# A change to a kernel

A Trainium2 kernel in raw Bass. Each change is traced through the code before it is run; then its result is given, and at the end why.

## The inputs

From the reference program:

~~~python
D_MODEL = 2048
BATCH = 1
SEQ = 256
DEPTH = 2
GRID_W = 64
CTX_LEN = 256
N_MIXERS = 2
N_ATTN = (DEPTH + N_MIXERS - 1) // N_MIXERS
N_CONV = DEPTH // N_MIXERS
DIFF_HEADS = 8
HEAD_DIM = 128
V_HEAD_DIM = 2 * HEAD_DIM
QK_WIDTH = DIFF_HEADS * 2 * HEAD_DIM
V_WIDTH = DIFF_HEADS * V_HEAD_DIM
QKV_WIDTH = 2 * QK_WIDTH + V_WIDTH
ROPE_THETA = 10000.0
Q_BLOCK = 128
CONV_W = 3
D_FF = 5632
N_MOD = 6
EPS = 1e-6
kernel_name = "hybrid_diffattn_shortconv_dit_trunk"
_drawn_inputs = setup_inputs
def setup_inputs(seed: int = 0) -> dict:
    key = jax.random.key(seed)
    ks = jax.random.split(key, 24)
    f32 = jnp.float32
    nrm = lambda k, shape, s: jax.random.normal(k, shape, f32) * s
    d = D_MODEL
    return {
        "x": nrm(ks[0], (BATCH, SEQ, d), 1.0),
        "c": nrm(ks[1], (BATCH, d), 1.0),
        "ctx": nrm(ks[2], (BATCH, CTX_LEN, d), 1.0),
        "c_ctx": nrm(ks[3], (d,), 1.0),
        "w_ada": nrm(ks[4], (DEPTH, d, N_MOD * d), 0.5 * d ** -0.5),
        "b_ada": nrm(ks[5], (DEPTH, N_MOD * d), 0.02),
        "attn_w_qkv": nrm(ks[6], (N_ATTN, d, QKV_WIDTH), d ** -0.5),
        "attn_w_o": nrm(ks[7], (N_ATTN, V_WIDTH, d), V_WIDTH ** -0.5),
        "attn_lambda_q1": nrm(ks[8], (N_ATTN, HEAD_DIM), 0.1),
        "attn_lambda_k1": nrm(ks[9], (N_ATTN, HEAD_DIM), 0.1),
        "attn_lambda_q2": nrm(ks[10], (N_ATTN, HEAD_DIM), 0.1),
        "attn_lambda_k2": nrm(ks[11], (N_ATTN, HEAD_DIM), 0.1),
        "attn_subln_gain": 1.0 + nrm(ks[12], (N_ATTN, V_HEAD_DIM), 0.02),
        "sconv_w_in": nrm(ks[13], (N_CONV, d, 3 * d), d ** -0.5),
        "sconv_conv": nrm(ks[14], (N_CONV, CONV_W, d), CONV_W ** -0.5),
        "sconv_w_out": nrm(ks[15], (N_CONV, d, d), d ** -0.5),
        "ffn_w_up": nrm(ks[16], (DEPTH, d, 2 * D_FF), d ** -0.5),
        "ffn_conv": nrm(ks[17], (DEPTH, CONV_W, 2 * D_FF), CONV_W ** -0.5),
        "ffn_w_down": nrm(ks[18], (DEPTH, D_FF, d), D_FF ** -0.5),
        "final_gain": 1.0 + nrm(ks[19], (d,), 0.02),
    }
def setup_inputs(seed=0):
    import zlib
    import numpy as np
    out = dict(_drawn_inputs(seed))
    spreads = {}
    factors = {'attn_lambda_q1': 5.025,
     'attn_lambda_k1': 6.644,
     'attn_lambda_q2': 5.146,
     'attn_lambda_k2': 4.212,
     'attn_subln_gain': 8.0,
     'final_gain': 2.919}
    for name, (base, spread) in spreads.items():
        noise = np.random.default_rng([zlib.crc32(name.encode()), seed]).standard_normal(out[name].shape)
        drawn = base * np.exp(spread * noise) if base else spread * noise
        out[name] = __import__('jax').numpy.asarray(drawn.astype(out[name].dtype))
    for name, factor in factors.items():
        out[name] = (out[name] * factor).astype(out[name].dtype)
    return out
~~~

## The kernel

This version passes the check below. Parts that the changes do not touch are left out, as marked.

~~~python
import concourse.bass as bass
from concourse import mybir
from contextlib import ExitStack
import math
F32 = mybir.dt.float32
F32R = mybir.dt.float32r
ACT = mybir.ActivationFunctionType
ALU = mybir.AluOpType
AX_X = mybir.AxisListType.X
P = 128
D = 2048
T = 256
KT = D // P
HEADS = 8
QK = 2048
D_FF = 5632
FT = D_FF // P
GRID_W = 64
# ... lines 19 to 26 left out
ADA_COLS = 512
ADA_SLABS = 6 * D // ADA_COLS
ADA_FIRST = 2 * D // ADA_COLS
# ... lines 30 to 33 left out
UNITS, SLABS = {}, {}
_u, _s = V_UNITS, 0
for _name, (_slabs, _units) in PHASES.items():
    UNITS[_name], SLABS[_name] = _u, _s
    _u += _slabs * _units
    _s += _slabs
B0, B1, COND, FGAIN, SUBLN, LAMB = 0, 96, 192, 224, 240, 242
CONV = (246, 246 + 3 * 88 + 3 * 16)
SCONV = 246 + 3 * 88
VECS = 246 + 3 * 88 + 3 * 16 + 3 * 88
# ... lines 44 to 52 stand in the diff
def sums_at(u):
    return ((0,), (1,), (2, 3), (4,), (5,), (6,), (7,), ())[u]
def down_tiles(k):
    return (4 * k, 4) if k < 8 else (32 + 3 * (k - 8), 3)
def program(nc, x, c, ctx_in, c_ctx, w_ada, b_ada, w_qkv, w_o, lq1, lk1, lq2, lk2, subln, w_in, conv_in,
# ... lines 58 to 61 left out
    ada_w = [tiles(w_ada[l]) for l in range(2)]
# ... lines 63 to 65 left out
    with ExitStack() as scope:
        KB = 1024
        start = (nc.sbuf_base + 511) // 512 * 512
        at_x = start
        at_u = at_x + 32 * KB
# ... lines 71 to 77 left out
        def at(name, shape, dt, offset):
            return nc.alloc_sbuf_tensor_at(name, shape, dt, offset=offset)
# ... lines 80 to 99 left out
        ctx_tok = at("ctx_tok", [P, 2, D], F32, at_u + 16 * KB)
        xn_l = at("xn_l", [P, KT, T], F32, at_res)
        xn_c = at("xn_c", [P, KT, T], F32, at_u + 32 * KB)
        early_ring = at("early_ring", [P, 2, 2, ADA_COLS], F32, at_u + 80 * KB)
        early_sum = at("early_sum", [P, ADA_COLS], F32, at_x + 16 * KB)
        start_ring = at("start_ring", [P, 4, 2, ADA_COLS], F32, at_u + 48 * KB)
# ... lines 106 to 111 stand in the diff
        v_rows = at("v_rows", [P, 4, D], F32, at_u)
        k_t = at("k_t", [P, 2 * HEADS, 2 * T], F32, at_u + 32 * KB)
        cs = at("cs", [P, KT, 2 * T], F32R, at_u + 64 * KB)
        attn = at_u + 64 * KB
# ... lines 116 to 135 left out
        ones = little("ones", [P, P])
# ... lines 137 to 142 left out
        vec = little("vec", [P, VECS])
        cond = little("cond", [P, 2, KT])
# ... lines 145 to 162 left out
        ps = scope.enter_context(nc.psum_tensor("ps", [P, 8, 512], F32))
        sem = lambda name: scope.enter_context(nc.semaphore(name))
        vecs_loaded, ident_loaded, x_loaded, ctx_loaded = sem("vecs_loaded"), sem("ident_loaded"), sem("x_loaded"), sem("ctx_loaded")
        vec0_loaded, vec0_turned, vec0_made = sem("vec0_loaded"), sem("vec0_turned"), sem("vec0_made")
        first_full = [sem(f"first_full{n}") for n in range(16)]
        first_used = sem("first_used")
        early_full = [sem("early_full0"), sem("early_full1")]
        v_kept, v_added = sem("v_kept"), sem("v_added")
        rope_loaded = sem("rope_loaded")
        start_full = [sem(f"start_full{n}") for n in range(4)]
        start_used = sem("start_used")
        sums_full = [sem(f"sums_full{n}") for n in range(4)]
        start_step, start_reduced = sem("start_step"), sem("start_reduced")
        ones_made, vecs_turned, vecs_made, plus_one = sem("ones_made"), sem("vecs_turned"), sem("vecs_made"), sem("plus_one")
        cond_made, lam_multiplied, lam_summed, lam_exped, lam_part, lam_made = (
            sem("cond_made"), sem("lam_multiplied"), sem("lam_summed"), sem("lam_exped"), sem("lam_part"), sem("lam_made"))
        rows_squared, rows_var, rows_inv, rows_rstd, rows_normed = (
            sem("rows_squared"), sem("rows_var"), sem("rows_inv"), sem("rows_rstd"), sem("rows_normed"))
        xn_turned, xn_kept, ctx_kept = sem("xn_turned"), sem("xn_kept"), sem("ctx_kept")
        mod_copied, mod_turned, mod_made, h_made, h_hi = (
            sem("mod_copied"), sem("mod_turned"), sem("mod_made"), sem("h_made"), sem("h_hi"))
        raw_full = [sem(f"raw_full{n}") for n in range(RING)]
# ... lines 185 to 190 stand in the diff
        rot_made, rope_part, rope_done = sem("rot_made"), sem("rope_part"), sem("rope_done")
        taps_mid, taps_first, taps_done = sem("taps_mid"), sem("taps_first"), sem("taps_done")
        silu_made, gated, act_hi_made, act_made = sem("silu_made"), sem("gated"), sem("act_hi_made"), sem("act_made")
        gx_made, z_mul, z_hi_made, z_made = sem("gx_made"), sem("z_mul"), sem("z_hi_made"), sem("z_made")
        res_made, sq_made, sq_added = sem("res_made"), sem("sq_made"), sem("sq_added")
        var_made, inv_made, rstd_made, xm_made, xh_made, xh_hi = (
            sem("var_made"), sem("inv_made"), sem("rstd_made"), sem("xm_made"), sem("xh_made"), sem("xh_hi"))
        scores_made, max_made, neg_made, exp_done = sem("scores_made"), sem("max_made"), sem("neg_made"), sem("exp_done")
        sum_inv, lam_scaled, p1_scaled, a_made = sem("sum_inv"), sem("lam_scaled"), sem("p1_scaled"), sem("a_made")
        at_made, at_copied, o_made, o_copied, o_squared = (
            sem("at_made"), sem("at_copied"), sem("o_made"), sem("o_copied"), sem("o_squared"))
        o_var, o_inverted, o_root, o_normed, o_turned, o_gained, o_hi = (
            sem("o_var"), sem("o_inverted"), sem("o_root"), sem("o_normed"), sem("o_turned"), sem("o_gained"), sem("o_hi"))
        xt_turned, xt_kept, xt_loaded = sem("xt_turned"), sem("xt_kept"), sem("xt_loaded")
        fin_gained, fin_turned, fin_kept, fin_stored = sem("fin_gained"), sem("fin_turned"), sem("fin_kept"), sem("fin_stored")
        fin_scaled = [sem("fin_scaled0"), sem("fin_scaled1")]
        block = scope.enter_context(nc.Block())
        def wait(eng, s, n):
            if isinstance(n, int) and n <= 0:
                return
            eng.wait_ge(s, n)
        def first(i, h):
            return isinstance(i, int) and i == 0 and h == 0
        def loop(eng, n, body):
            body(0)
            if n > 1:
                with eng.Fori(1, n) as i:
                    body(i)
        def pair_loop(eng, body):
            body(0)
            body(1)
            with eng.Fori(2, 4) as i:
                body(i)
        def o_loop(eng, body):
            body(1)
# ... lines 226 to 237 stand in the diff
                return ada_w[0][:, 2 * q:2 * q + 2, col:col + ADA_COLS]
            def to_multiply(n):
                g, q = n // 8 + 1, n % 8
                wait(sp, start_used, n - 3)
                sp.dma_start(start_ring[:, n % 4, :, :], ada_rows(q, SH1 * P + g * ADA_COLS)).then_inc(start_full[n % 4], 16)
            def to_sum(n):
                g, q = n // 8 + 1, n % 8
                sp.wait_ge(start_step, 32 if n < 4 else 32 + 4 * (n - 3))
                sp.dma_start(sums_slot(n), ada_rows(q, SC1 * P + g * ADA_COLS)).then_inc(sums_full[n % 4], 16)
            def load(quad, slot, w, tile, n_tiles, col):
                wait(sp, lo_made, 4 * quad + slot - 3)
# ... lines 249 to 251 left out
            def v_unit(n):
                g, slab, k = n // 8, n % 8 // 2, n % 2
                wait(sp, lo_made, n - 3)
                sp.dma_start(wide[:, n % 4, :, :], qkv_w[:, 4 * g + 2 * k:4 * g + 2 * k + 2, slab * VSLAB + 2 * QK:(slab + 1) * VSLAB + 2 * QK]
                             ).then_inc(raw_full[n % 4], 16)
            for q in range(8):
                for b, col in enumerate((SC1, SH1)):
                    sp.dma_start(first_chunk(b, q), ada_rows(q, col * P)).then_inc(first_full[8 * b + q], 16)
# ... lines 260 to 310 left out
        def _(pool):
            nc.gpsimd.memset(ones[:, :], 1.0).then_inc(ones_made, 1)
# ... lines 313 to 322 left out
                          (r[0:88, 5 + n, :], rows(conv_ffn[1, n]))]
            for dst, src in loads:
                pool.dma_start(dst, src).then_inc(vecs_loaded, 16)
# ... lines 326 to 332 stand in the diff
                    wait(pool, ada_step, 16 * j + (2 * q + 2 - 2 * slots))
                    pool.dma_start(ada_slot(q % slots),
                                   ada_w[layer][:, 2 * q:2 * q + 2, bass.ds(col, ADA_COLS)]
                                   ).then_inc(ada_full[q % slots], 16)
            pool.wait_ge(first_used, 8)
            for j in range(ADA_WIDE[0]):
                for q in range(8):
                    wait(pool, ada_step, 16 * j + 2 * q - 2)
                    pool.dma_start(early_ring[:, q % 2, :, :],
                                   ada_w[0][:, 2 * q:2 * q + 2, (ADA_FIRST + j) * ADA_COLS:(ADA_FIRST + j + 1) * ADA_COLS]
                                   ).then_inc(early_full[q % 2], 16)
            wide_slab = lambda j: ada_slab(j, 0, j * ADA_COLS + ADA_FIRST * ADA_COLS, ADA_SLOTS_KV)
            wide_slab(ADA_WIDE[0])
            with pool.Fori(ADA_WIDE[0] + 1, ADA_WIDE[1]) as j:
# ... lines 347 to 356 stand in the diff
            rows = lambda v: v.rearrange("(t p) -> t p", p=P)
            se.dma_start(vec_rows[96:112, 0, :], rows(c[0])).then_inc(vec0_loaded, 16)
            se.dma_start(vec_rows[112:128, 0, :], rows(c_ctx)).then_inc(vec0_loaded, 16)
            se.dma_start(vec_rows[0:96, 0, :], rows(b_ada[0])).then_inc(vec0_loaded, 16)
            se.wait_ge(vec0_made, 1)
            nc.scalar.activation(cond[:, :, :], vec[:, COND:COND + 32].rearrange("p (c k) -> p c k", c=2), ACT.Silu).then_inc(cond_made, 1)
            for n, (loaded, tok) in enumerate(((x_loaded, x_tok), (ctx_loaded, ctx_tok))):
                se.wait_ge(loaded, 16)
                for t in range(2):
                    wait(se, rows_squared, 2 * n + t)
# ... lines 367 to 375 left out
            def copy_rows(g):
# ... lines 377 to 380 left out
                wait(se, mod_turned, g)
# ... lines 382 to 391 left out
            def hi(quad, slot, n_tiles=KU):
                se.wait_ge(raw_full[slot], 16 * quad + 16)
                wait(se, w_used, 4 * quad + slot - 3)
# ... lines 395 to 403 left out
            def keep_v(n):
                slab = n // 2
                se.wait_ge(w_used, n + 1)
                bank = task_bank(n)
                nc.scalar.activation(v_rows[:, 2 * (n % 2):2 * (n % 2) + 2, slab * VSLAB:(slab + 1) * VSLAB], ps[:, bank:bank + 2, :], ACT.Copy
                                     ).then_inc(v_kept, 1)
            for g in range(4):
                for u in range(8):
# ... lines 412 to 421 left out
                    if u == 7 and g < 3:
                        if g == 1:
                            se.wait_ge(ada_reduced, ADA_WIDE[0])
                        modulate(g + 1, 0)
                        modulate(g + 1, 1)
            def copy_a(phase, s, bank, dst, per_slab=4):
                if phase == "o" and isinstance(s, int) and s == 0:
                    se.wait_ge(w_used, UNITS["o"] + O_FIRST.index((0, 3)) + 1)
# ... lines 430 to 532 left out
            def square_o(h, parity):
                for t in range(2):
# ... lines 535 to 537 left out
                    nc.scalar.activation(o_square[:, :], o_rows[:, parity, t, :], ACT.Square,
                                         accum_out=o_sum[:, t, bass.ds(h, 1)]).then_inc(o_squared, 1)
            def root(h):
                se.wait_ge(o_inverted, h + 1)
                nc.scalar.activation(o_rstd[:, :, bass.ds(h, 1)], o_inv[:, :, bass.ds(h, 1)], ACT.Sqrt).then_inc(o_root, 1)
            def gain(h):
# ... lines 544 to 549 left out
                nc.scalar.activation(heads_out[:, bass.ds(2 * h, 2), 0:T], o_feat[:, :, :], ACT.Copy).then_inc(o_hi, 1)
# ... lines 551 to 577 left out
            def keep_x(*parts):
                if parts[0] == 0:
                    se.wait_ge(ada_step, 16 * ADA_WIDE[1])
# ... lines 581 to 604 left out
            se.wait_ge(ada_added, 12)
            def o_pair(i):
                for h in range(2):
                    for k in range(4):
                        hi(2 * i + (UNITS["o"] // 4 + h), k)
                        if isinstance(i, int) and h == 0 and k < 2:
                            res_point(k + 2, "o", 0, 0, RES["o"])
# ... lines 612 to 618 stand in the diff
                                hi(4 * i + (UNITS[phase] // 4 + 2 * p + h), k)
                                if first(i, p + h):
                                    tail(k)
                                elif h == 0:
                                    v_up_point(k, phase, 2 * i + (p - 1), 1)
                                else:
                                    g_point(k, phase, 2 * i + p, 0)
                                    if k == 1 and not first(i, p):
                                        up_hi(phase, 2 * i + (p - 1))
                up_loop(se, phase, four)
            def down(phase, up_phase):
# ... lines 630 to 640 left out
                                    keep_rows(2 * i + (h - 1), 1 - h)
                loop(se, 4, pair)
            def o_tail(k):
                res_point(k, "o", 7, 1, RES["o"])
# ... lines 645 to 651 stand in the diff
                    if k == 2:
                        wait(se, gx_made, j)
                        copy_a("sin", 3 * j, 2 * h, part_a[:, :, :])
                elif which == 1:
                    if k == 2:
                        wait(se, taps_done, j + TAPS["sin"])
                        copy_a("sin", 3 * j + 1, 2 * h, y[:, :, :])
                    if k == 3:
                        se.wait_ge(gx_made, j + 1)
                        wait(se, z_mul, j)
# ... lines 662 to 665 left out
                else:
                    if k == 2:
                        wait(se, z_made, j)
                        copy_a("sin", 3 * j + 2, 2 * h, part_c[:, :, :])
                    if k == 3:
                        se.wait_ge(z_mul, j + 1)
                        nc.scalar.activation(z[:, bass.ds(2 * j, 2), 0:T], part_c[:, :, :], ACT.Copy).then_inc(z_hi_made, 1)
            def sin_six(i):
                for n in range(6):
                    for k in range(4):
                        hi(6 * i + (UNITS["sin"] // 4 + n), k)
# ... lines 677 to 683 stand in the diff
                        else:
                            sin_point(k, 2 * i + n // 3, (n - 1) % 2, n % 3 - 1)
            pair_loop(se, sin_six)
            def so_pair(i):
# ... lines 688 to 694 stand in the diff
                        else:
                            res_point(k, "so", 2 * i + (h - 1), 1 - h, RES["so"])
            loop(se, 4, so_pair)
# ... lines 698 to 704 stand in the diff
            for k in range(4):
                res_point(k, "dn1", 7, 1, RES["dn1"], 12)
            nc.scalar.activation(row_rstd[:, 2:3], row_inv[:, 2:3], ACT.Sqrt)
            keep_rows(7, 1)
# ... lines 709 to 714 left out
        def _(ve):
# ... lines 716 to 727 left out
            nc.vector.tensor_copy(ctx_mod[:, :], vec[:, 0:32]).then_inc(plus_one, 1)
            def norm_rows(n, tok):
                of = slice(2 * n, 2 * n + 2)
                ve.wait_ge(rows_squared, 2 * n + 2)
                nc.vector.tensor_scalar(row_var[:, of], row_sum[:, of], 1.0 / D, EPS, ALU.mult, ALU.add).then_inc(rows_var, 1)
# ... lines 733 to 738 left out
            def turn_kept():
# ... lines 740 to 748 left out
                nc.vector.tensor_tensor(lam_prod[:, :], lam4[:, 0, :], lam4[:, 1, :], ALU.mult).then_inc(lam_multiplied, 1)
# ... lines 750 to 768 left out
            def start_chunk(g, q):
# ... lines 770 to 776 left out
                for t in (2 * q, 2 * q + 1):
                    for m in range(2):
                        w, scalar = rows[:, t % 2, :], cond[:, m, t:t + 1]
                        if t == 0:
                            wait(ve, start_reduced, g)
                            nc.vector.tensor_scalar(start_sum[:, m, :], w, scalar, None, ALU.mult).then_inc(start_step, 1)
                        else:
                            ve.wait_ge(start_step, 32 * g + 2 * t + m - 1)
                            nc.vector.scalar_tensor_tensor(out=start_sum[:, m, :], in0=w, scalar=scalar, in1=start_sum[:, m, :],
                                                           op0=ALU.mult, op1=ALU.add).then_inc(start_step, 1)
# ... lines 787 to 811 left out
            def add_v(n):
                slab = n % 8 // 2
                ve.wait_ge(w_used, n + 1)
                bank = task_bank(n)
                v = v_rows[:, 2 * (n % 2):2 * (n % 2) + 2, slab * VSLAB:(slab + 1) * VSLAB]
                wait(ve, v_added, n - 15)
                nc.vector.tensor_tensor(v, v, ps[:, bank:bank + 2, :], ALU.add).then_inc(v_added, 1)
            def ada_chunk(j, q, sums=ada_sum, buffers=1):
                if isinstance(j, int) and j < ADA_WIDE[0]:
                    ve.wait_ge(early_full[q % 2], 64 * j + 16 * (q // 2 + 1))
                    rows = early_ring[:, q % 2, :, :]
                elif buffers == 2:
                    slot = q % ADA_SLOTS_KV
                    ve.wait_ge(ada_full[slot], 32 * j + 16 * (q // ADA_SLOTS_KV + 1 - 2 * ADA_WIDE[0]))
                    rows = ada_slot(slot)
                else:
                    slot = q % ADA_SLOTS
                    ve.wait_ge(ada_full[slot], 64 * j + 16 * (q // ADA_SLOTS + 1 - 2 * ADA_WIDE[0] - 2 * ADA_WIDE[1]))
                    rows = ada_slot(slot)
                for b in range(2):
                    t = 2 * q + b
                    w, scalar = rows[:, b, :], cond[:, 0, t:t + 1]
                    if t == 0:
                        wait(ve, ada_reduced, j + (1 - buffers))
                        nc.vector.tensor_scalar(sums[:, :], w, scalar, None, ALU.mult).then_inc(ada_step, 1)
                    else:
# ... lines 838 to 846 stand in the diff
                    n = 8 * g + u
                    if n + 2 < V_UNITS:
                        lo((n + 2) // 4, (n + 2) % 4)
                    if n >= 10:
# ... lines 851 to 873 left out
            def ada_in_pair(phase, i, h, k):
                j = 2 * i + ADA_AT[phase]
                sums = (ada_sum, ada_sum_b)[h]
                ada_chunk(j + h, 2 * k, sums, 2)
                ada_chunk(j + h, 2 * k + 1, sums, 2)
                if k == 3:
                    ada_add(j + (h - 1))
            def ada_spread(j, n):
# ... lines 882 to 904 stand in the diff
            two = lambda t: t[:, :].unsqueeze(1).broadcast_to([P, 2, T])
            def rope(r, dst, n_slabs):
                if isinstance(r, int) and r == 0:
# ... lines 908 to 911 left out
                nc.vector.tensor_tensor(rot[:, :, :], rot[:, :, :], two(rope_sin), ALU.mult).then_inc(rope_part, 1)
                ve.wait_ge(rope_part, r + 1)
                nc.vector.tensor_tensor(dst, dst, rot[:, :, :], ALU.add).then_inc(rope_done, 1)
            def k_point(k, s, h):
                if k == 2:
                    kc = k_t[:, bass.ds(2 * s, 2), T:2 * T]
                    ve.wait_ge(ctx_copied, s + 1)
                    nc.vector.tensor_tensor(kc, kc, ps[:, 2:4, T:2 * T], ALU.add).then_inc(ctx_read, 1)
# ... lines 920 to 925 left out
            def res_point(k, phase, s, h, gate):
# ... lines 927 to 935 left out
                if k == 3 and not (isinstance(s, int) and s == 7):
                    n = s + RES[phase]
                    ve.wait_ge(sq_made, n + 1)
                    if isinstance(s, int) and s == 0:
                        nc.vector.tensor_copy(part_b[:, :, :], part_c[:, :, :]).then_inc(sq_added, 1)
                    else:
                        ve.wait_ge(sq_added, n)
                        nc.vector.tensor_tensor(part_b[:, :, :], part_b[:, :, :], part_c[:, :, :], ALU.add).then_inc(sq_added, 1)
            def norm_tail(n_norm):
                ve.wait_ge(sq_added, 8 * (n_norm + 1))
                nc.vector.tensor_scalar(part_c[:, 1, :], ps[:, 7, 0:T], 1.0 / D, EPS, ALU.mult, ALU.add).then_inc(var_made, 1)
# ... lines 947 to 950 left out
                def scaled(n):
                    v = xm[:, bass.ds(2 * n, 2), T:2 * T]
                    nc.vector.tensor_tensor(v, v, rstd, ALU.mult).then_inc(xm_made, 1)
# ... lines 954 to 1110 left out
            def o_pair(i):
                for h in range(2):
                    for k in range(4):
# ... lines 1114 to 1117 left out
                        if n % 3 == 0:
                            ada_chunk(ADA_AT["o"], n // 3)
                        if n == 23:
                            ada_add(ADA_AT["o"])
                        res_point(k, "o", 2 * i + (h - 1), 1 - h, B0 + G1)
# ... lines 1123 to 1129 stand in the diff
                                lo(4 * i + (UNITS[phase] // 4 + 2 * p + h), k)
                                if first(i, p + h):
                                    tail(k)
                                elif h == 0:
                                    v_up_point(k, phase, 2 * i + (p - 1), 1)
                                else:
                                    if not first(i, p):
                                        if k == 0:
                                            gate_pair(phase, 2 * i + (p - 1))
                                        if k == 1:
# ... lines 1140 to 1153 stand in the diff
                    for h in range(2):
# ... lines 1155 to 1161 stand in the diff
                                    gate_pair(up_phase, FT // 2 - 1)
                                if k == 5:
                                    low_pair(up_phase, FT // 2 - 1)
                            else:
# ... lines 1166 to 1173 left out
            def sin_point(k, j, h, which):
# ... lines 1175 to 1177 left out
                if which == 1:
                    if k == 2:
                        add_b(n, 2 * h, y[:, :, :])
                        ve.wait_ge(acc_read, n + 1)
                        nc.vector.tensor_tensor(y[:, :, :], y[:, :, :], part_a[:, :, :], ALU.mult).then_inc(gx_made, 1)
                    if k == 3:
                        taps("sin", j, 0, part_b)
                if which == 2:
                    if k == 2:
                        add_b(n, 2 * h, part_c[:, :, :])
                        ve.wait_ge(acc_read, n + 1)
                        ve.wait_ge(taps_done, j + (TAPS["sin"] + 1))
                        nc.vector.tensor_tensor(part_c[:, :, :], part_c[:, :, :], part_b[:, :, :], ALU.mult).then_inc(z_mul, 1)
# ... lines 1191 to 1194 left out
            def sin_six(i):
                for n in range(6):
                    for k in range(4):
                        lo(6 * i + (UNITS["sin"] // 4 + n), k)
                        if first(i, n):
                            res_point(k, "dn0", 7, 1, B0 + G2)
                            if k == 3:
                                norm_tail(1)
                        elif n % 3 == 0:
# ... lines 1204 to 1211 stand in the diff
                        lo(2 * i + (UNITS["so"] // 4 + h), k)
                        if first(i, h):
# ... lines 1214 to 1227 stand in the diff
                    norm_tail(2)
            up("up1", so_tail)
            down("dn1", "up1", B1 + G2, False)
            for k in range(4):
                res_point(k, "dn1", 7, 1, B1 + G2)
            ve.wait_ge(sq_added, 32)
# ... lines 1234 to 1240 left out
            nc.vector.tensor_scalar(out_tok[:, 0, :], out_tok[:, 0, :], row_rstd[:, 0:1], None, ALU.mult).then_inc(fin_scaled[0], 1)
        @block.tensor
        def _(pe):
            mm = nc.tensor.matmul
# ... lines 1245 to 1249 left out
            def turn_tokens(n, tok):
                pe.wait_ge(rows_normed, 2 * n + 2)
                for i in range(8):
                    if n == 0:
                        wait(pe, xn_kept, i - 1)
# ... lines 1255 to 1277 left out
            def make_mods(g):
                pe.wait_ge(mod_copied, g + 1)
                wait(pe, mod_made, 2 * g)
# ... lines 1281 to 1302 left out
            def v_half(n, g, slab, k):
                task, src = 8 * g + 2 * slab + n, (xs, cs)[n]
                bank, u = task_bank(task), 8 * g + 2 * slab + k
# ... lines 1306 to 1314 left out
                if n == 1:
                    last.then_inc(w_used, 1)
            def ada_reduce(j, sums=ada_sum, bank=6):
                pe.wait_ge(ada_step, 16 * j + 16)
                wait(pe, ada_added, j)
# ... lines 1320 to 1325 stand in the diff
                    task = 8 * g + 2 * slab + n
                    if slab == 0 and k == 0:
                        pe.wait_ge(xs_ready, 2 * g + n + 1)
                    if task == 2:
# ... lines 1330 to 1337 left out
                    if 8 * g + e == 4:
                        pe.wait_ge(lam_multiplied, 1)
                        mm(ps[:, 7, 16:18], ones[:, :], lam_prod[:, :], start=True, stop=True).then_inc(lam_summed, 1)
# ... lines 1341 to 1344 left out
                    if g < 3 and e == 12:
                        if g == 0:
                            pe.wait_ge(lam_exped, 1)
                        if g == 1:
                            pe.wait_ge(ada_added, 2)
# ... lines 1350 to 1352 left out
            def k_unit(i, h, k):
                pe.wait_ge(lo_made, 8 * i + (UNITS["k"] + 4 * h + k + 1))
# ... lines 1355 to 1365 left out
                last.then_inc(w_used, 1)
            def unit(quad, slot, bank, src, tile, n_tiles, is_first, is_last):
# ... lines 1368 to 1375 left out
                last.then_inc(w_used, 1)
            def sum_squares(n_norm):
                pe.wait_ge(sq_added, 8 * n_norm + 7)
# ... lines 1379 to 1383 left out
                last.then_inc(sq_added, 1)
            def k_pair(i):
                for h in range(2):
                    if first(i, h):
                        pe.wait_ge(v_added, 23)
                    else:
                        wait(pe, acc_read, 2 * i + (h - 1))
# ... lines 1391 to 1425 left out
            def attention_point(k, h, parity):
# ... lines 1427 to 1437 left out
                if k == 2:
                    if at(0):
                        wait(pe, o_gained, h - 1)
# ... lines 1441 to 1459 left out
            def turn_x(*parts):
                pe.wait_ge(xt_loaded, 16)
                for n in parts:
                    wait(pe, xt_kept, n - 1)
# ... lines 1464 to 1497 left out
            def narrow(phase, i, src, ready):
                for h in range(2):
                    if first(i, h - 1):
                        pe.wait_ge(acc_read, SLABS[phase])
                    elif not first(i, h):
                        pe.wait_ge(acc_read, 2 * i + (SLABS[phase] + h - 1))
                    for k in range(4):
# ... lines 1505 to 1520 stand in the diff
                            if first(i, g) or first(i, g - 1):
                                pe.wait_ge(acc_read, SLABS[phase])
                            else:
                                pe.wait_ge(acc_read, 4 * i + (SLABS[phase] + g - 1))
                            for k in range(4):
# ... lines 1526 to 1533 stand in the diff
                wait(pe, fin_kept, s - 1)
                for t in range(2):
                    for m in range(2):
# ... lines 1537 to 1558 left out
            def sin_six(i):
                for n in range(6):
                    if first(i, n) or first(i, n - 1):
                        pe.wait_ge(acc_read, SLABS["sin"])
                    else:
                        pe.wait_ge(acc_read, 6 * i + (SLABS["sin"] + n - 1))
                    for k in range(4):
# ... lines 1566 to 1582 stand in the diff
            pe.wait_ge(sq_made, 32)
            for t in range(2):
                for part in (part_b, part_c):
                    for m in range(2):
                        last = mm(ps[:, 6 + t, 0:1], part[:, m, P * t:P * t + P], ones[:, 0:1],
                                  start=(part is part_b and m == 0), stop=(part is part_c and m == 1))
            last.then_inc(sq_added, 1)
# ... lines 1590 to 1601 left out
def _rope_tables(np):
# ... lines 1603 to 1605 left out
    col = np.tile(np.arange(GRID_W, dtype=np.float32), T // GRID_W)
# ... lines 1607 to 1610 left out
def kernel(**inputs):
# ... lines 1612 to 1622 left out
    cos, sin = _rope_tables(_np)
# ... lines 1624 to 1630 left out
~~~

## The check

Each version is built for the chip and then run in the instruction-level simulator with its race detector on. The run must end, and the outputs must be finite and agree with the reference within bounds. A version can fail by a data race, a semaphore race, a deadlock, NaN or inf, wrong values, a read of memory that it has not written, or a refusal by the build. The simulator fills memory that was never written with NaN and refuses most reads of bytes that still belong to an earlier tile. The race detector takes semaphore waits and drains, with what follows from them, as order. Queue order serves between TensorE's matmuls and transposes, except in the row-tile case below; on another engine it does not order a compute instruction's write after an earlier compute instruction's read, whatever the distance. It also counts as data races, when nothing orders them, two engines on one PSUM bank and 32-partition quadrant, reads included; two matmuls from different row tiles of one tiling mode into one bank and quadrant; and two Pool instructions in which different Q7 cores both read or both write the same 16 partitions, the cores being counted from each operand's start partition. A wait on an engine's compute instruction covers its earlier compute instructions. Most reads of SBUF or PSUM bytes last written under another tensor's name are refused, padding included.

## Change 1, to the kernel above

~~~diff
--- before.py
+++ after.py
@@ -44,9 +44,11 @@
 SH1, SC1, G1, SH2, SC2, G2 = (16 * n for n in range(6))
 SC1_1, SH1_1, SC2_1, SH2_1 = 0, 16, 48, 64
 NORMS = ((B0 + SC2, B0 + SH2), (B1 + SC1_1, B1 + SH1_1), (B1 + SC2_1, B1 + SH2_1))
-ADA_AT = {"k": 4, "o": 12, "up0": 13, "dn0": 24, "sin": 28, "so": 34, "up1": 36}
+ADA_AT = {"k": 4, "o": 12, "up0": 13, "dn0": 16}
+BROAD_AT = {"up0": 0, "sin": 2, "up1": 4}
+BROAD_COLS = (SC1 * P, SH1 * P, SC2 * P, SH2 * P, G2 * P)
+BROAD_VECS = (B1 + SC1_1, B1 + SH1_1, B1 + SC2_1, B1 + SH2_1, B1 + G2)
 ADA_WIDE = (2, 12)
-ADA_UP = {"up0": 11, "up1": 4}
 O_FIRST = ((0, 0), (0, 1), (1, 0), (1, 1), (0, 2), (1, 2), (0, 3), (1, 3))
 def task_bank(n):
     return 2 * (n % 3)
@@ -106,6 +108,8 @@
         first_x = at("first_x", [P, 8, 2, ADA_COLS], F32, at_x)
         first_c = at("first_c", [P, 8, 2, ADA_COLS], F32, at_u + 64 * KB)
         vec_rows = at("vec_rows", [P, 8, P], F32, at_hi + 12 * KB)
+        broad_ring = at("broad_ring", [P, 2, D], F32, at_u + 64 * KB)
+        broad_sum = at("broad_sum", [P, D], F32, at_u + 80 * KB)
         mod_rows = at("mod_rows", [2, ADA_COLS], F32, at_ada + 4 * KB)
         start_sum = at("start_sum", [P, 2, ADA_COLS], F32, at_ada)
         squares = at("squares", [P, D], F32, at_lo)
@@ -185,6 +189,8 @@
         hi_made, lo_made, w_used = sem("hi_made"), sem("lo_made"), sem("w_used")
         ada_full = [sem(f"ada_full{n}") for n in range(ADA_SLOTS_KV)]
         ada_step, ada_reduced, ada_added = sem("ada_step"), sem("ada_reduced"), sem("ada_added")
+        broad_full = [sem("broad_full0"), sem("broad_full1")]
+        broad_step, broad_reduced, broad_added = sem("broad_step"), sem("broad_reduced"), sem("broad_added")
         a_copied, acc_read = sem("a_copied"), sem("acc_read")
         ctx_copied, ctx_read = sem("ctx_copied"), sem("ctx_read")
         xs_ready = sem("xs_ready")
@@ -226,12 +232,21 @@
             with eng.Fori(2, 4) as i:
                 body(i)
         def up_loop(eng, phase, body):
-            body(0, True)
-            with eng.Fori(1, ADA_UP[phase]) as i:
-                body(i, True)
-            if ADA_UP[phase] < FT // 4:
-                with eng.Fori(ADA_UP[phase], FT // 4) as i:
-                    body(i, False)
+            body(0)
+            if phase == "up0":
+                with eng.Fori(0, 2) as g:
+                    for third in range(3):
+                        body(3 * g + (third + 1), broad=(g, third))
+                with eng.Fori(7, 10) as i:
+                    body(i, ada=i + (ADA_AT["up0"] - 7))
+                body(10)
+            else:
+                for third in range(3):
+                    body(third + 1, broad=(BROAD_AT["up1"], third))
+                with eng.Fori(4, 11) as i:
+                    body(i)
+        def broad_at(n):
+            return next((t for t in range(16) if t * 5 // 2 == n), None)
         @block.sync
         def _(sp):
             def ada_rows(q, col):
@@ -326,7 +341,7 @@
             assert len(loads) == 21
             def ada_slab(j, layer, col, slots=ADA_SLOTS):
                 for q in range(8):
-                    if isinstance(j, int) and q == 0:
+                    if isinstance(j, int) and j == ADA_WIDE[0] and q == 0:
                         pool.wait_ge(xs_ready, 8)
                         pool.dma_start(rope_cos[:, :], rope_cos_in).then_inc(rope_loaded, 16)
                         pool.dma_start(rope_sin[:, :], rope_sin_in).then_inc(rope_loaded, 16)
@@ -347,10 +362,24 @@
                 wide_slab(j)
             pool.wait_ge(w_used, UNITS["o"])
             pool.dma_start(x_again[:, :, :], x_rows).then_inc(xt_loaded, 16)
-            for layer, first_slab, end, col in ((0, ADA_WIDE[1], 16, (ADA_FIRST + ADA_WIDE[1]) * ADA_COLS), (1, 16, 20, SC1 * P), (1, 20, 24, 0),
-                                                (1, 24, 28, G1 * P), (1, 28, 32, SC2 * P), (1, 32, 36, SH2 * P), (1, 36, 40, G2 * P)):
+            def broad_slab(b):
+                for t in range(16):
+                    wait(pool, broad_step, 16 * b + t - 1)
+                    pool.dma_start(broad_ring[:, t % 2, :], ada_w[1][:, t, BROAD_COLS[b]:BROAD_COLS[b] + D]).then_inc(broad_full[t % 2], 16)
+            def slabs(layer, first_slab, end, col):
                 with pool.Fori(first_slab, end) as j:
                     ada_slab(j, layer, j * ADA_COLS + (col - first_slab * ADA_COLS))
+            slabs(0, ADA_AT["o"], ADA_AT["o"] + 1, (ADA_FIRST + ADA_AT["o"]) * ADA_COLS)
+            pool.wait_ge(sq_added, 8)
+            broad_slab(0)
+            broad_slab(1)
+            slabs(0, ADA_AT["up0"], ADA_AT["dn0"], (ADA_FIRST + ADA_AT["up0"]) * ADA_COLS)
+            slabs(1, ADA_AT["dn0"], ADA_AT["dn0"] + 4, G1 * P)
+            pool.wait_ge(w_used, UNITS["sin"])
+            broad_slab(2)
+            broad_slab(3)
+            pool.wait_ge(sq_added, 24)
+            broad_slab(4)
         @block.scalar
         def _(se):
             se.dma_start(ident[:, :], ident_in).then_inc(ident_loaded, 16)
@@ -612,7 +641,7 @@
                         res_point(k, "o", 2 * i + (h - 1), 1 - h, RES["o"])
             o_loop(se, o_pair)
             def up(phase, tail):
-                def four(i, ada):
+                def four(i, ada=None, broad=None):
                     for p in range(2):
                         for h in range(2):
                             for k in range(4):
@@ -645,7 +674,7 @@
                 if k == 3:
                     norm_tail(0)
             up("up0", o_tail)
-            se.wait_ge(ada_added, 20)
+            se.wait_ge(broad_added, 1)
             down("dn0", "up0")
             def sin_point(k, j, h, which):
                 if which == 0:
@@ -677,7 +706,7 @@
                         if first(i, n):
                             res_point(k, "dn0", 7, 1, RES["dn0"], 12)
                             if k == 3:
-                                se.wait_ge(ada_added, 24)
+                                se.wait_ge(broad_added, 2)
                                 norm_tail(1)
                         elif n % 3 == 0:
                             sin_point(k, 2 * i + (n // 3 - 1), (n - 1) % 2, 2)
@@ -688,7 +717,7 @@
                 for h in range(2):
                     for k in range(4):
                         if first(i, h - 1) and k == 3:
-                            se.wait_ge(ada_added, 32)
+                            se.wait_ge(broad_added, 3)
                         hi(2 * i + (UNITS["so"] // 4 + h), k)
                         if first(i, h):
                             sin_point(k, 7, 1, 2)
@@ -698,7 +727,7 @@
             def so_tail(k):
                 res_point(k, "so", 7, 1, RES["so"])
                 if k == 3:
-                    se.wait_ge(ada_added, 36)
+                    se.wait_ge(broad_added, 4)
                     norm_tail(2)
             up("up1", so_tail)
             down("dn1", "up1")
@@ -838,9 +867,22 @@
                         ve.wait_ge(ada_step, 16 * j + t)
                         nc.vector.scalar_tensor_tensor(out=sums[:, :], in0=w, scalar=scalar, in1=sums[:, :],
                                                        op0=ALU.mult, op1=ALU.add).then_inc(ada_step, 1)
-            def ada_add(j, bank=6):
+            def broad_chunk(b, t):
+                ve.wait_ge(broad_full[t % 2], 128 * b + 16 * (t // 2 + 1))
+                w, scalar = broad_ring[:, t % 2, :], cond[:, 0, t:t + 1]
+                if t == 0:
+                    nc.vector.tensor_scalar(broad_sum[:, :], w, scalar, None, ALU.mult).then_inc(broad_step, 1)
+                else:
+                    ve.wait_ge(broad_step, 16 * b + t)
+                    nc.vector.scalar_tensor_tensor(out=broad_sum[:, :], in0=w, scalar=scalar, in1=broad_sum[:, :],
+                                                   op0=ALU.mult, op1=ALU.add).then_inc(broad_step, 1)
+            def broad_add(b):
+                ve.wait_ge(broad_reduced, b + 1)
+                v = vec[:, BROAD_VECS[b]:BROAD_VECS[b] + 16] if isinstance(b, int) else vec[:, bass.ds(16 * b + BROAD_VECS[0], 16)]
+                nc.vector.tensor_tensor(v, v, ps[:, 7, 0:16], ALU.add).then_inc(broad_added, 1)
+            def ada_add(j, bank=6, first_vec=4 * ADA_FIRST):
                 ve.wait_ge(ada_reduced, j + 1)
-                v = vec[:, bass.ds(4 * j + 4 * ADA_FIRST, 4)]
+                v = vec[:, bass.ds(4 * j + first_vec, 4)]
                 nc.vector.tensor_tensor(v, v, ps[:, bank, 0:4], ALU.add).then_inc(ada_added, 1)
             for g in range(4):
                 for u in range(8):
@@ -882,23 +924,7 @@
                 if n < 16 and n % 2 == 0:
                     ada_chunk(j, n // 2)
                 if n == 20:
-                    ada_add(j)
-            def ada_two(j, n):
-                if n < 8:
-                    ada_chunk(j, n)
-                if n == 12:
-                    ada_add(j)
-                if 11 <= n < 19:
-                    ada_chunk(j + 1, n - 11)
-                if n == 23:
-                    ada_add(j + 1)
-            def ada_in_24(phase, i, n):
-                if phase == "dn0":
-                    ada_spread(i + ADA_AT[phase], n)
-                elif isinstance(i, int):
-                    ada_two(2 * i + ADA_AT[phase], n)
-                else:
-                    ada_spread(i + (ADA_AT[phase] + 2), n)
+                    ada_add(j, first_vec=B1 + G1 - 4 * ADA_AT["dn0"])
             def add_b(n, bank, dst):
                 ve.wait_ge(a_copied, n + 1)
                 nc.vector.tensor_tensor(dst, dst, ps[:, bank:bank + 2, T:2 * T], ALU.add).then_inc(acc_read, 1)
@@ -1123,7 +1149,7 @@
             for i in range(1, 4):
                 o_pair(i)
             def up(phase, tail):
-                def four(i, ada):
+                def four(i, ada=None, broad=None):
                     for p in range(2):
                         for h in range(2):
                             for k in range(4):
@@ -1140,14 +1166,17 @@
                                             low_pair(phase, 2 * i + (p - 1))
                                     g_point(k, phase, 2 * i + p, 0)
                                 n = 8 * p + 4 * h + k
-                                if ada:
-                                    j = i + ADA_AT[phase]
-                                    if n == 3 and first(i, p + h):
-                                        ada_chunk(j, 2)
-                                    if n < 8 and not (n == 2 and first(i, p + h)):
-                                        ada_chunk(j, n)
+                                if ada is not None:
+                                    if n < 8:
+                                        ada_chunk(ada, n)
                                     if n == 14:
-                                        ada_add(j)
+                                        ada_add(ada)
+                                if broad is not None:
+                                    m = n + 16 * broad[1]
+                                    if broad_at(m) is not None:
+                                        broad_chunk(broad[0], broad_at(m))
+                                    if m == 45:
+                                        broad_add(broad[0])
                 up_loop(ve, phase, four)
             def down(phase, up_phase, gate, ada):
                 def pair(i):
@@ -1155,7 +1184,7 @@
                         for k in range(12):
                             lo(6 * i + (UNITS[phase] // 4 + 3 * h + k // 4), k % 4, down_tiles(k)[1])
                             if ada:
-                                ada_in_24(phase, i, 12 * h + k)
+                                ada_spread(i + ADA_AT["dn0"], 12 * h + k)
                             if first(i, h):
                                 v_up_point(k, up_phase, FT // 2 - 1, 1)
                                 if k == 4:
@@ -1204,8 +1233,13 @@
                             sin_point(k, 2 * i + (n // 3 - 1), (n - 1) % 2, 2)
                         else:
                             sin_point(k, 2 * i + n // 3, (n - 1) % 2, n % 3 - 1)
-                        ada_in_24("sin", i, 4 * n + k)
-            pair_loop(ve, sin_six)
+                        m, b = 24 * (i % 2) + 4 * n + k, BROAD_AT["sin"] + i // 2
+                        if broad_at(m - 4) is not None:
+                            broad_chunk(b, broad_at(m - 4))
+                        if m == 47:
+                            broad_add(b)
+            for i in range(4):
+                sin_six(i)
             def so_pair(i):
                 for h in range(2):
                     for k in range(4):
@@ -1214,14 +1248,7 @@
                             sin_point(k, 7, 1, 2)
                         else:
                             res_point(k, "so", 2 * i + (h - 1), 1 - h, B1 + G1)
-                        n = 8 * i + 4 * h + k
-                        if n in (16, 31):
-                            ada_add(ADA_AT["so"] + n // 31)
-                        for q in range(16):
-                            if q % 8 * 13 // 8 + 16 * (q // 8) == n:
-                                ada_chunk(ADA_AT["so"] + q // 8, q % 8)
-            for i in range(4):
-                so_pair(i)
+            loop(ve, 4, so_pair)
             def so_tail(k):
                 res_point(k, "so", 7, 1, B1 + G1)
                 if k == 3:
@@ -1320,6 +1347,11 @@
                 for t in range(4):
                     last = mm(ps[:, bank, t:t + 1], sums[:, P * t:P * t + P], ones[:, 0:1], start=True, stop=True)
                 last.then_inc(ada_reduced, 1)
+            def broad_reduce(b):
+                pe.wait_ge(broad_step, 16 * b + 16)
+                for t in range(16):
+                    last = mm(ps[:, 7, t:t + 1], broad_sum[:, P * t:P * t + P], ones[:, 0:1], start=True, stop=True)
+                last.then_inc(broad_reduced, 1)
             for g in range(4):
                 for e in range(16):
                     slab, n, k = e // 4, e % 4 // 2, e % 2
@@ -1505,16 +1537,13 @@
                         if first(i, h):
                             ready(k)
                         unit(2 * i + (UNITS[phase] // 4 + h), k, 2 * h, src, 4 * k, 4, k == 0, k == 3)
-                        n = 8 * i + 4 * h + k
-                        if phase == "o" and n == 8 + 22:
+                        if phase == "o" and i == 3 and 4 * h + k == 6:
                             ada_reduce(ADA_AT["o"])
-                        if phase == "so" and n in (13, 29):
-                            ada_reduce(ADA_AT["so"] + n // 29)
             for i in range(1, 4):
                 narrow("o", i, heads_out, None)
             def up(phase, n_ready, n_norm):
                 sum_squares(n_norm)
-                def four(i, ada):
+                def four(i, ada=None, broad=None):
                     for p in range(2):
                         for h in range(2):
                             g = 2 * p + h
@@ -1526,8 +1555,10 @@
                                 if first(i, g):
                                     pe.wait_ge(xs_ready, n_ready + 2 * (k + 1))
                                 unit(4 * i + (UNITS[phase] // 4 + g), k, 2 * h, xs, 4 * k, 4, k == 0, k == 3)
-                                if ada and 4 * g + k == 8:
-                                    ada_reduce(i + ADA_AT[phase])
+                                if ada is not None and 4 * g + k == 8:
+                                    ada_reduce(ada)
+                                if broad is not None and 16 * broad[1] + 4 * g + k == 39:
+                                    broad_reduce(broad[0])
                 up_loop(pe, phase, four)
             def turn_rows(s, h):
                 pe.wait_ge(fin_gained, s + 1)
@@ -1566,17 +1597,15 @@
                         if first(i, n):
                             pe.wait_ge(xs_ready, 24 + 2 * (k + 1))
                         unit(6 * i + (UNITS["sin"] // 4 + n), k, 2 * (n % 2), xs, 4 * k, 4, k == 0, k == 3)
-                        if isinstance(i, int) and 4 * n + k == 7:
-                            ada_reduce(2 * i + ADA_AT["sin"])
-                        if 4 * n + k == 18:
-                            ada_reduce(2 * i + (ADA_AT["sin"] + 1) if isinstance(i, int) else i + (ADA_AT["sin"] + 2))
-            pair_loop(pe, sin_six)
+                        if 24 * (i % 2) + 4 * n + k == 43:
+                            broad_reduce(BROAD_AT["sin"] + i // 2)
+            for i in range(4):
+                sin_six(i)
             def z_ready(k):
                 pe.wait_ge(z_made, 8 if k == 3 else 7)
                 if k == 0:
                     pe.wait_ge(acc_read, SLABS["so"] - 1)
-            for i in range(4):
-                narrow("so", i, z, z_ready)
+            loop(pe, 4, lambda i: narrow("so", i, z, z_ready))
             up("up1", 32, 2)
             down("dn1", False)
             pe.wait_ge(sq_added, 31)
~~~

### Trace

1. Hunks in order.
- Constants: `ADA_AT` shrinks to slabs 12, 13, 16. `BROAD_*` are added and `ADA_UP` goes.
- SBUF: `broad_ring` [P,2,2048] F32 is 16 KB at `at_u`+64K. `broad_sum` is 8 KB at +80K.
- Five semaphores: `broad_full0/1`, `broad_step`, `broad_reduced`, `broad_added`.
- `up_loop` is rebuilt; `broad_at` maps points to chunks.
- Pool: the rope guard gets `j == ADA_WIDE[0]`, and the slab list is replaced.
- ScalarE: four waits move to `broad_added`.
- VectorE: `broad_chunk`, `broad_add`, and `first_vec` in `ada_add`; `ada_two` and `ada_in_24` go; sin is unrolled and so is rolled.
- TensorE: `broad_reduce` into bank 7; the sin and so loops change.

2. Slab numbering. The wide slabs end at 11 (`ADA_WIDE[1]` = 12). Pool then issues 12, 13..15, 16..19. VectorE takes 12 in o, then `ada=i + (13 - 7)` for i = 7, 8, 9, giving 13, 14, 15, then `i + 16` for i = 0..3 in dn0. Both orders are consecutive, so `64 * j + ...` on `ada_full` keeps its meaning.

3. Columns and vectors. `slabs(1, 16, 20, G1 * P)`: j = 16 gives 8192 + 4096 − 8192 = 4096 = 32·128, the G1 columns. `first_vec` = 96 + 32 − 64 = 64, so j = 16 writes vec 128 = B1+G1 and j = 19 writes 140..143. Layer 0 has `4 * ADA_FIRST` = 32, so j = 15 writes 92..95. For broad, `BROAD_COLS` = SC1, SH1, SC2, SH2, G2 pairs with vec B1+0, 16, 48, 64, 80. The register form 16·g + 96 serves only g = 0, 1, giving 96 and 112. All correct.

4. Ring handshake. Do the counts hold? Pool waits for `16 * b + t - 1`. The slot's last reader is chunk 16b+t−2, which brings the count to exactly that. b=0: t=0 and t=1 skip; t=2 waits for 1. b=1: t=0 waits for 15, t=1 for 16. b=4, t=15 waits for 78. VectorE waits for `128 * b + 16 * (t // 2 + 1)`: eight DMAs per slot per b make 128. A slot's next DMA is issued only after VectorE has waited for the full increment of the previous one, so no two DMAs in flight share a semaphore.

5. Chunk points. `t * 5 // 2` gives 0, 2, 5, 7, 10, 12, 15, 17, 20, 22, 25, 27, 30, 32, 35, 37: sixteen distinct values. In up the last chunk is m = 37, the reduction follows unit 39, and the add is at 45. In sin, chunks sit at m = 4..41, reduction at 43, add at 47. Could VectorE at 45 hold TensorE short of 39? TensorE's slab 9 needs `acc_read` only through slab 7, long supplied, and lo pieces up to 39 precede point 45. At sin m = 47, TensorE's slab 10 needs slabs through 8 read, also past. TensorE's wait on `broad_step` needs only VectorE work at 37 or 41, which depends on no later unit. No cycle.

6. Trip coverage. up0: body(0); g = 0, 1 with thirds 0..2 gives i = 1..6; then 7..9; then 10. up1: 0, 1..3, 4..10. Eleven each. Engines using `up_loop` run the same i sequence. Composite expressions such as `16 * j` with j = i + constant were already formed, so 4·(3g+1) is the same kind.

7. `broad_sum` reuse. Chunk 0 of b+1 overwrites what TensorE read for b. `broad_add(b)` waits for `broad_reduced` at b+1 and precedes that chunk on VectorE. Accumulation steps each wait for `broad_step` 16b+t, so same-engine read after write is ordered by semaphore.

8. Bank 7. It also takes `sum_squares`, read by `norm_tail` on VectorE. Can `broad_reduce(0)` write while `norm_tail(0)` reads? It waits for `broad_step` 16, incremented by VectorE after that read, and a wait covers earlier instructions. Conversely `sum_squares(1)` waits for `sq_added` 15, from VectorE after `broad_add(1)`; `sum_squares(2)` waits for 23, after `broad_add(3)`; the final sums wait for 31, after `broad_add(4)`. The sixteen matmuls are single-matmul groups, so clearing of bits by `start` harms no partial sum: the Trainium skill's PSUM page says only bits are cleared, not data. Units use banks 0..3.

9. SBUF bytes +64K..+88K. Attention buffers lived here. Pool waits for `sq_added` 8, the eighth being TensorE's in `sum_squares(0)`, after all o matmuls and their inputs. `act`'s placement is left out. If its 44 tiles of 2 KB start at `at_u`, tiles 32..43 overlap; pair 16 is first finished at i = 8, whereas broad 1 ends at i = 6. `broad_add(1)` precedes the gating that `act` writers wait for, so that overlap would be ordered. Broad 2 waits for `w_used` = `UNITS["sin"]`, after every dn0 read. Broad 4 waits for `sq_added` 24 (TensorE's, after so) and ends at up1 i = 3. `z`'s address is left out; nothing printed puts it here.

10. `sq_added` waits by Pool. Value 8: seven from VectorE, one from TensorE; VectorE waits for 8 in `norm_tail` before its ninth. Value 24 likewise. No ambiguous increment.

11. Removed waits. `ada_added` 20, 24, 32, 36 guarded SC1, SH1, SC2, SH2; these become `broad_added` 1, 2, 3, 4, the same vectors. Each is produced in an earlier phase, so ScalarE cannot hang. G1's last add (slab 19) no longer has a following `ada_reduce` waiting for it. Is VectorE's later read in so ordered? Later `broad_step` increments are waited for by TensorE, whose `broad_reduced` VectorE awaits in sin. G2 (b = 4) is read in dn1, after later round trips such as `a_copied` and `acc_read`.

12. so loop. Registers i = 1..3 give s = 2i−1 and 2i, at most 6; s = 0 stays an integer from body(0). `narrow` tests `phase == "o"` before `i == 3`, so no register comparison occurs. ScalarE still uses `loop` with the same trips. The unrolled sin passes integers 0..3, and `i % 2`, `i // 2` are plain.

13. Legality. DMA shapes are [P,2048] on both sides. Matmul operands are F32 SBUF, one output column each. VectorE takes one PSUM input in `broad_add`. Every byte of ring and sum is written under its own name before reading.

14. Weighing: no fault follows from the printed lines. The riskiest access is the DMA into `broad_ring` over reused bytes, closed by `pool.wait_ge(sq_added, 8)`, `w_used` at `UNITS["sin"]` and `sq_added` 24. The remaining risk is the unseen placement of `z` and its neighbours. The forecast is a pass.

Verdict before the run: it passes the check (chance of passing: 77 in 100).

### Result

The version passed the check. It also gave the right result on a Trainium2 chip.

## Why change 1 passed

A near version failed with a data race:

~~~text
RaceCondition: Single-core race (core 0)
READ(rope_cos_87) without proper synchronization with prior op WRITE(rope_cos_87) that updates rope_loaded to 48, but this READ only waited on rope_loaded >= 32. The prior op is SDMA packets on SWDGE queue 0 (qPoolDynamic) engines 0,1,2,3,4,5,6,7,8,9,10,11,12,13,14,15 (#120 on engine 0).
Prior Instruction I-1125 :  PL DMACopy wait:S[xs_ready]>=8 out=[dt.float32@rope_cos_87_set:[[256, 128], [1, 256]]] in=[dt.float32@in_rope_cos_dram_set:[[256, 128], [1, 256]]] queue=qPoolDynamic mode=Copy oob_is_err=True cce_op=AluOpType.bypass single_packet=False ant_dge_precooked=False  update:S[rope_loaded]+=16
[cut]
~~~

From that version to this one:

~~~diff
--- before.py
+++ after.py
@@ -342,5 +342,5 @@
             def ada_slab(j, layer, col, slots=ADA_SLOTS):
                 for q in range(8):
-                    if isinstance(j, int) and q == 0:
+                    if isinstance(j, int) and j == ADA_WIDE[0] and q == 0:
                         pool.wait_ge(xs_ready, 8)
                         pool.dma_start(rope_cos[:, :], rope_cos_in).then_inc(rope_loaded, 16)
~~~

The easiest place to break was the rope-table load inside `ada_slab`. It sits under a test meant to hold once. Before change 1 the only printed integer call was `wide_slab(ADA_WIDE[0])`; the printed Fori calls had more than one trip. Change 1 adds `slabs(0, ADA_AT["o"], ADA_AT["o"] + 1, ...)`, a Fori from 12 to 13.

In the near version, guarded by `isinstance(j, int) and q == 0`, the message shows the cos DMA, I-1125, with `xs_ready` >= 8, raising `rope_loaded` to 48. One cos and one sin load give 32, so this is a third load. Likely the one-trip Fori hands its body a plain integer 12; its code is not printed. The reader waited only for 32, so nothing orders it with the reload of `rope_cos`.

The line `j == ADA_WIDE[0]` limits the load to j = 2, so `rope_loaded` ends at 32 and the tables are written once. The deciding rule, from the message and the given check, is that a read waiting for 32 is not ordered with a write signalled at 48. The new ring is also kept in order, by `wait(pool, broad_step, 16 * b + t - 1)` and 128 per b on each `broad_full`.

The trace in hindsight. Step 1 is inexact in one line: the new `ADA_AT` also keeps `"k": 4`, so it does not shrink to 12, 13 and 16 alone; nothing later rests on that. Steps 4, 7, 8 and 11 carry the forecast; their counts recompute: 78 for the last ring wait, 128 per slot, `sq_added` 15, 23 and 31 around bank 7. The gap is the rope guard: step 1 lists it, and no later step asks why it was added or what the one-trip `slabs` call does to `isinstance(j, int)`. Step 2 names slab 12 without testing that. Step 9 rests on left-out placements: of the `act` tiles by an "if", and of `z` by finding nothing printed that puts it there. The result settles that doubt for the check: no overlap was reported and the values agreed, also on the chip.

To carry over. When a change adds a loop of a single trip around a helper that tests `isinstance(j, int)` for one-time work, check whether that work now runs again and raises its semaphore past what readers wait for.
